# A change to a kernel

A Trainium2 kernel in raw Bass. Each change is traced through the code before it is run; then its result is given, and at the end why.

## The inputs

From the reference program:

~~~python
D_MODEL = 1024
BATCH = 1
SEQ = 256
DEPTH = 2
D_FF = 2816
NORM_EPS = 1e-6
HY_WIDTH = D_MODEL // 4
HY_ORDER = 2
HY_SHORT = 3
HY_BANDS = 16
HY_EMB = 1 + 2 * HY_BANDS
HY_FILTER_HIDDEN = 64
HY_FAST_DECAY_PCT = 0.3
HY_SLOW_DECAY_PCT = 1.5
HY_DECAY_TARGET = 1e-2
HY_DECAY_SHIFT = 0.0
HY_IN = (HY_ORDER + 1) * HY_WIDTH
MLA_HEADS = 4
MLA_QK_NOPE = 128
MLA_QK_ROPE = 64
MLA_V_HEAD = 128
MLA_Q_LORA = D_MODEL // 4
MLA_KV_LORA = D_MODEL // 8
MLA_WIDTH = MLA_HEADS * MLA_V_HEAD
ROPE_BASE = 10000.0
Q_BLOCK = 128
GLA_HEADS = 4
GLA_WIDTH = D_MODEL // 4
GLA_KEY = GLA_WIDTH // 2
GLA_DK = GLA_KEY // GLA_HEADS
GLA_DV = GLA_WIDTH // GLA_HEADS
GLA_GATE_RANK = 16
GLA_GATE_NORM = 16.0
GLA_CHUNK = 64
MIX_WIDTH = HY_WIDTH + MLA_WIDTH + GLA_WIDTH
IN_SPLITS = (HY_IN, MLA_Q_LORA, MLA_KV_LORA, MLA_QK_ROPE, GLA_KEY, GLA_KEY, GLA_WIDTH, GLA_GATE_RANK, GLA_GATE_RANK, GLA_WIDTH)
IN_WIDTH = sum(IN_SPLITS)
kernel_name = 'hybrid_hyena_mla_gla_macaron_encoder'
~~~

The reference program's inputs, by name, type and shape:

~~~text
x: float32 [1, 256, 1024]
ffn1_norm: float32 [2, 1024]
ffn1_w_gate: float32 [2, 1024, 2816]
ffn1_w_up: float32 [2, 1024, 2816]
ffn1_w_down: float32 [2, 2816, 1024]
mix_norm: float32 [2, 1024]
w_in: float32 [2, 1024, 2016]
hy_conv_w: float32 [2, 3, 768]
hy_conv_b: float32 [2, 768]
hy_filt_w1: float32 [2, 33, 64]
hy_filt_b1: float32 [2, 64]
hy_filt_freq1: float32 [2, 64]
hy_filt_w2: float32 [2, 64, 64]
hy_filt_b2: float32 [2, 64]
hy_filt_freq2: float32 [2, 64]
hy_filt_w3: float32 [2, 64, 1024]
hy_skip: float32 [2, 2, 256]
hy_out_norm: float32 [2, 256]
mla_q_norm: float32 [2, 256]
mla_w_uq: float32 [2, 256, 768]
mla_kv_norm: float32 [2, 128]
mla_w_ukv: float32 [2, 128, 1024]
mla_out_norm: float32 [2, 512]
gla_w_gate_fwd: float32 [2, 16, 128]
gla_b_gate_fwd: float32 [2, 128]
gla_w_gate_bwd: float32 [2, 16, 128]
gla_b_gate_bwd: float32 [2, 128]
gla_head_norm: float32 [2, 64]
w_out: float32 [2, 1024, 1024]
ffn2_norm: float32 [2, 1024]
ffn2_w_gate: float32 [2, 1024, 2816]
ffn2_w_up: float32 [2, 1024, 2816]
ffn2_w_down: float32 [2, 2816, 1024]
final_norm: float32 [1024]
~~~

## The kernel

This version passes the check below. Parts that the changes do not touch are left out, as marked.

~~~python
from contextlib import ExitStack
import math
import numpy as np
import concourse.bass as bass
from concourse import mybir
F32 = mybir.dt.float32
F32R = mybir.dt.float32r
U8 = mybir.dt.uint8
ACT = mybir.ActivationFunctionType
ALU = mybir.AluOpType
AX = mybir.AxisListType
P = 128
SEQ, D, FF, DEPTH = 256, 1024, 2816, 2
T = SEQ // P
KD = D // P
CH = FF // 256
RING = 3
SLOT = 4 * 512
FFN_SLOTS = 3 * CH
MIX = FFN_SLOTS
MIX_SLOTS = 15
FFN2 = MIX + MIX_SLOTS
SLOTS = FFN2 + FFN_SLOTS
S_G3, S_G2, S_G1, S_G4, S_UQN, S_UQR, S_UKV, S_WO = (MIX + n for n in (0, 2, 4, 6, 8, 9, 10, 11))
assert SLOTS % RING == 0 and CH % 2 == 1
HYW, HYE, HYF = 256, 33, 64
H, DN, DR, DV = 4, 128, 64, 128
GDK, GDV = 32, 64
LEVELS = 8
EPS = 1e-6
MLA_SCALE = float(DN + DR) ** -0.5
(C_G1, C_GM, C_G2, C_QN, C_KVN, C_GO, C_W0, C_W1, C_W2, C_CB, C_BG, C_FB1, C_FF1, C_FB2, C_FF2,
 NPAR) = np.cumsum([0, 8, 8, 8, 2, 1, 8, 6, 6, 6, 6, 2, 1, 1, 1, 1]).tolist()
I_D, I_CQ, I_M, I_H, I_G, I_EPS, I_POW, NCST = (128 + np.cumsum([0, 2, 4, 2, 2, 8, 8, 8])).tolist()
# ... lines 35 to 37 left out
TWO_PI_A, TWO_PI_B = 6.28125, 2029.0 / 2 ** 20
TWO_PI_C = 2 * math.pi - TWO_PI_A - TWO_PI_B
ROUND = 1.5 * 2 ** 23
PI_F = 3.1415925
Y_TILES = [(0, 1), (2, 3), (4, 5), (6, 7)]
Y_BANKS = [5, 4, 5, 4]
TAP_BANKS = [5, 6, 4, 7]
X_BANKS = [0, 2, 1, 3]
NORMS = 3
TURNS = 4
LINKS = {"dve": 26, "pool": 49, "act": 2, "pool_end": 4}
class Mark:
    def __init__(self, sem, per):
        self.sem, self.per = sem, per
    def at(self, l, v=1):
        return l * self.per + v
def pos(n):
    return (n + 1) % RING
def build(nc, x_d, w_d, par_d, cst_d, fil_d, gate_d, dft_d, rope_d, mask_d, fin_d, out_d):
    with ExitStack() as ctx:
        def sb(name, shape, dt=F32):
            return ctx.enter_context(nc.sbuf_tensor(name, shape, dt))
        def mark(name, per):
            return Mark(ctx.enter_context(nc.semaphore(name)), per)
        raw = [sb(f"w_raw{i}", [P, 4, 512]) for i in range(RING)]
        WH = [sb(f"w_high{i}", [P, 4, 512], F32R) for i in range(RING)]
        WL = [sb(f"w_low{i}", [P, 4, 512], F32R) for i in range(RING)]
        x = sb("x", [P, T, D])
        xn = sb("x_normed", [P, T, D])
        XB = sb("xT_split", [P, KD, 2, SEQ], F32R)
        XH, XL = XB[:, :, 0, :], XB[:, :, 1, :]
        sg = sb("silu_gate", [P, 2, SEQ])
        hid = sb("hidden", [P, 2, SEQ])
        HHB = [sb(f"hT_high{i}", [P, 2, SEQ], F32R) for i in range(2)]
        HLB = [sb(f"hT_low{i}", [P, 2, SEQ], F32R) for i in range(2)]
        HH, HL = HHB[0], HLB[0]
        diag = sb("diag_rstd", [P, T, P])
        row = diag[:].rearrange("p t n -> p (t n)")
        KVH = sb("kvT_high", [P, SEQ], F32R)
        KVL = sb("kvT_low", [P, SEQ], F32R)
        par_next = sb("par_next", [P, DEPTH, NPAR])
        par = sb("par", [P, NPAR])
# ... lines 80 to 87 left out
        KA = sb("filter_re", [P, 2, 512])
        KI = sb("filter_im", [P, 2, 512])
        scratch = sb("mixer_scratch", [P, 16896])
        cols = [0]
        def view(*dims, at=None):
            n = int(np.prod(dims))
            a = cols[0] if at is None else at
            if at is None:
                cols[0] += n
            v = scratch[:, a:a + n]
            if len(dims) == 2:
                v = v.rearrange("p (a b) -> p a b", b=dims[1])
            if len(dims) == 3:
                v = v.rearrange("p (a b c) -> p a b c", b=dims[1], c=dims[2])
            return v
        QN, QR, KN = view(H, SEQ), view(2, SEQ), view(H, SEQ)
        VM = view(T, H * DV)
        PE_ = view(H, SEQ)
        PT = view(2, H, P)
        AD = view(H, T, P)
        AC = view(H, T, P)
        Y = view(4, SEQ)
        TT = view(4, SEQ)
        ODD = TT.rearrange("p (a b) n -> p a (b n)", b=2)
        filter_cols = cols[0]
        KR = view(2, SEQ)
        QK = view(2, SEQ)
        G = view(4, SEQ)
        Z = scratch[:, cols[0]:cols[0] + 4 * SEQ].rearrange("p (a b c) -> p a b c", a=2, b=2)
        QKL = [view(2, SEQ), view(2, SEQ), sb("level_qk2", [P, 2, SEQ])[:], sb("level_qk3", [P, 2, SEQ])[:]]
        VG, RG = view(T, 256), view(T, 256)
        C = view(4, SEQ)
        NV = view(3, T, 256)
        KT = view(2, T, DR)
        assert cols[0] <= 16896, cols[0]
        part, both = NV[:, 0], NV[:, 1]
        XG = [v.rearrange("p a b -> p (a b)") for v in (Y, TT)]
        fil = scratch[:, 0:NFIL]
        at = NFIL
        H1, H2 = view(SEQ, at=at), view(SEQ, at=at + SEQ)
        ARG, TURN = view(SEQ, at=at + 2 * SEQ), view(SEQ, at=at + 3 * SEQ)
        HW = view(2, T, 512, at=at + 4 * SEQ)
        HS = view(T, 512, at=at + 4 * SEQ + 2048)
        HD = view(T, 512, at=at + 4 * SEQ + 3072)
        assert at + 4 * SEQ + 4096 <= filter_cols
        PS = ctx.enter_context(nc.psum_tensor("psum", [P, 8, 512], F32))
# ... lines 134 to 136 left out
        quarter = [mark(f"first_quarter{i}", 0) for i in range(8)]
        s_qh, s_ql, s_col = mark("quarter_high", 0), mark("quarter_low", 0), mark("spare_column", 0)
        s_hi, s_lo, s_used = mark("slot_high", SLOTS), mark("slot_low", SLOTS), mark("slot_used", SLOTS)
        s_par, s_mask, s_kz = mark("params_copied", 1), mark("masks_made", 0), mark("k_rope_zeros", 0)
        s_fil1, s_fil = mark("filter_mlp_landed", 16), mark("filter_pack_landed", 48)
        s_x = mark("x_updated", 4 * NORMS)
        s_ss, s_rstd, s_dg = mark("squares_summed", 4 * NORMS), mark("rstd", 2 * NORMS), mark("rstd_diagonal", 2)
        s_rm, s_rc = mark("rstd_row", 2), mark("rstd_row_copied", 2)
        s_sum = mark("bank_summed", 3 * NORMS)
        s_tr, s_xh, s_xl = (mark(n, 4 * TURNS) for n in ("turned", "turned_high", "turned_low"))
        s_part, s_both = mark("part_copied", 4 * CH), mark("parts_added", 4 * CH)
        s_gn, s_silu, s_h, s_hh, s_hl = (mark(n, 4 * CH) for n in ("gate_normed", "silu", "hidden_done", "hT_high_done", "hT_low_done"))
        s_gain, s_xg, s_y, s_ya, s_out = (mark(n, 0) for n in ("final_gain", "x_gained", "final_normed", "final_quarter_normed", "out_landed"))
        f_rd = mark("filter_mm_read", 2)
        f_mm, f_arg, f_sin = mark("filter_mm", 2), mark("sine_argument", 2), mark("sine", 2)
        f_w3, f_hw, f_hs = mark("filter_taps", 4), mark("taps_windowed", 4), mark("taps_summed", 1)
        k_mm, k_oc, k_ev = mark("filter_dft", 4), mark("filter_odd_copied", 2), mark("filter_spectrum", 2)
        c_base, c_conv, c_tr, c_nat = mark("conv_centre", 6), mark("conv_done", 6), mark("conv_turned", 3), mark("conv_natural", 3)
        g_qk, g_in, g_z, g_az = mark("gla_qk", 1), mark("gate_in", 1), mark("gate_mm", 1), mark("gate_logits", 1)
# ... lines 156 to 173 left out
        def linker(e, name):
            linked[name] = 0
            def link(l, ins):
                linked[name] += 1
                ins.then_inc(chain[name].sem, 1)
                e.wait_ge(chain[name].sem, chain[name].at(l, linked[name]))
            return link
        def hold(e, name):
            e.sem_inc(s_step[name].sem, 1)
        def used(l, n):
            return s_used.at(l, n + RING + 1)
        def parts(j):
            return [(t, n) for t in range(T) for n in range(2)] if j == 1 else [(t, n) for n in range(2) for t in range(T)]
        def rstd_col(j, t):
            return st[:, T_R + 2 * (j % NORMS) + t:T_R + 2 * (j % NORMS) + t + 1]
        def filled(v, n):
            if not isinstance(n, int):
                return v[:]
            return v[:, 0:2, 0:256] if n == S_UQR else v[:, 0:2, :] if n in (S_UQN, S_UKV) else v[:]
        def halves(v):
            return v.rearrange("p (t m) -> p t m", t=T)
        def in_order(v):
            return halves(v)
        def by_parity(v):
            return v.rearrange("p (m t) -> p t m", t=T)
        block = ctx.enter_context(nc.Block())
        @block.sync
        def _(e):
            def fetch(n, p):
                src = w_d[bass.ds(n, 1), :, :].rearrange("s p n -> (s p) n")
                e.dma_start(raw[p][:].rearrange("p a b -> p (a b)"), src).then_inc(landed[p].sem, 16)
            def stream(first, last):
                with e.Fori(first, last) as i:
                    for u in range(RING):
                        e.wait_ge(s_lo.sem, (i - 1) * RING + u + 1)
                        fetch(i * RING + u, pos(u))
            def half_x(n, m):
                c = slice(n * 512, (n + 1) * 512)
                e.dma_start(x[:, :, c], x_d[:, c].rearrange("(t p) n -> p t n", t=T)).then_inc(m.sem, 16)
            def part(n, q):
                e.dma_start(raw[pos(n)][:, q, :], w_d[n, :, q * 512:(q + 1) * 512]).then_inc(quarter[4 * n + q].sem, 16)
# ... lines 215 to 235 left out
        def _(e):
# ... lines 237 to 240 left out
            def rstd(l, m, v, src, dst, inv, n, done):
                e.wait_ge(m.sem, m.at(l, v))
                a, b = st[:, src:src + n], st[:, dst:dst + n]
                link(l, e.tensor_tensor(b, a, cst[:, inv:inv + n], ALU.mult))
                link(l, e.tensor_tensor(b, b, cst[:, I_EPS:I_EPS + n], ALU.add))
                e.tensor_tensor(b, b, cst[:, I_POW:I_POW + n], ALU.pow).then_inc(done.sem, 1)
            def x_rstd(l, j, link=link, ll=None):
                ll = l if ll is None else ll
                for t in range(T):
                    r = rstd_col(j, t)
                    for n in range(2):
                        e.wait_ge(s_ss.sem, s_ss.at(l, 4 * j + parts(j).index((t, n)) + 1))
                        s = st[:, T_SS + 2 * t + n:T_SS + 2 * t + n + 1]
                        if n == 0:
                            link(ll, e.tensor_tensor(r, s, cst[:, I_D:I_D + 1], ALU.add))
                        else:
                            link(ll, e.tensor_tensor(r, r, s, ALU.add))
                    e.tensor_tensor(r, r, cst[:, I_POW:I_POW + 1], ALU.pow).then_inc(s_rstd.sem, 1)
            def levels(l, b):
                B = 1 << b
# ... lines 261 to 263 left out
                sb_, pf, sf, pb_ = g
                def add(to, side, of, oside, i, last=False):
                    o = of[:, :, oside, i:i + 1].to_broadcast([P, n, B])
                    return e.tensor_tensor(to[:, :, side, :], to[:, :, side, :], o, ALU.add)
                link(l, add(sf, 0, pf, 1, B - 1))
                link(l, add(pb_, 1, sb_, 0, 0))
                link(l, add(pf, 1, pf, 0, B - 1))
                add(sb_, 0, sb_, 1, 0).then_inc(g_gu.sem, 1)
            with e.Fori(0, DEPTH) as l:
                e.wait_ge(s_xh.sem, s_xh.at(l, 2))
                for rows_, a, b in ((HYF, F_Z, F_SKIP), (P, F_WIN, F_Z), (1, F_SKIP, NFIL)):
                    src = fil_d[bass.ds(l, 1), 0:rows_, a:b].rearrange("s p n -> (s p) n")
                    e.dma_start(fil[0:rows_, a:b], src).then_inc((s_fil1 if a == F_Z else s_fil).sem, 16)
                e.dma_start(wg[64:96, :, :].rearrange("p a b -> p (a b)"), gate_d[bass.ds(l, 1), :, :].rearrange("s p n -> (s p) n")).then_inc(s_fil.sem, 16)
                x_rstd(l, 0)
                x_rstd(l, 1)
                for o in range(2):
                    for p in range(T):
                        e.wait_ge(f_hw.sem, f_hw.at(l, o * 2 + p + 1))
                        a, b = HW[:, o, p, 0:256], HW[:, o, p, 256:512]
                        link(l, e.tensor_tensor(HS[:, p, o * 256:(o + 1) * 256], a, b, ALU.add))
                        link(l, e.tensor_tensor(HD[:, p, o * 256:(o + 1) * 256], a, b, ALU.subtract))
                e.tensor_tensor(HS[0:1, 0, :], HS[0:1, 0, :], fil[0:1, F_SKIP:F_SKIP + 512], ALU.add).then_inc(f_hs.sem, 1)
                rstd(l, q_ss, 1, T_S4, T_R4, I_CQ, 4, q_r)
# ... lines 288 to 292 left out
                levels(l, 3)
                levels(l, 4)
                levels(l, 5)
                rstd(l, h_sq, 2, T_SH, T_RH, I_H, 2, h_r)
                levels(l, 6)
                rstd(l, a_sq, 2, T_SM, T_RM, I_M, 2, a_r)
                rstd(l, g_s8, 1, T_S8, T_R8, I_G, 8, g_r8)
                x_rstd(l, 2)
                e.wait_ge(s_par1.sem, 16)
                e.wait_ge(s_xl.sem, s_xl.at(l, 4 * TURNS))
                hold(e, "pool")
                e.tensor_copy(par[:], par_next[:, bass.ds(l, 1), :].rearrange("p a b -> p (a b)")).then_inc(s_par.sem, 1)
            x_rstd(DEPTH, 0, linker(e, "pool_end"), 0)
        @block.scalar
        def _(e):
            link = linker(e, "act")
            e.dma_start(cst[:], cst_d).then_inc(s_cst.sem, 16)
            e.dma_start(par[:], par_d[:, 0:NPAR]).then_inc(s_par0.sem, 16)
            e.dma_start(par_next[:].rearrange("p a b -> p (a b)"), par_d[:, NPAR:]).then_inc(s_par1.sem, 16)
            def hi(l, n, occ=None):
                p, k = (pos(n), n // RING + 1) if occ is None else occ
                e.wait_ge(landed[p].sem, l * landed[p].per + k * 16)
                e.wait_ge(s_used.sem, l * SLOTS + n + 1)
                e.activation(filled(WH[p], n), filled(raw[p], n), ACT.Copy).then_inc(s_hi.sem, 1)
            def hi_part(n, q):
                e.wait_ge(quarter[4 * n + q].sem, 16)
                e.activation(WH[pos(n)][:, q, :], raw[pos(n)][:, q, :], ACT.Copy).then_inc((s_qh if q < 3 else s_hi).sem, 1)
            def squares(l, j):
                for i, (t, n) in enumerate(parts(j)):
                    c = T_SS + 2 * t + n
                    if l == 0 and j == 0:
                        e.wait_ge((s_in0, s_in1)[n].sem, 16)
                    else:
                        e.wait_ge(s_x.sem, s_x.at(l, 4 * j + 1 + i))
                    e.activation(xn[:, t, n * 512:(n + 1) * 512], x[:, t, n * 512:(n + 1) * 512], ACT.Square,
                                 accum_out=st[:, c:c + 1]).then_inc(s_ss.sem, 1)
            def turned_high(l, j, g, bank, tiles, col, by=in_order):
                e.wait_ge(s_tr.sem, s_tr.at(l, 4 * j + g + 1))
                for n, k in enumerate(tiles):
                    r = e.activation(by(XH[:, k, :]), halves(PS[:, bank, n * SEQ:(n + 1) * SEQ]), ACT.Copy, scale=par[:, col + k:col + k + 1])
                r.then_inc(s_xh.sem, 1)
            def norm(l, turn, col, slot):
                hi(l, slot)
                squares(l, 1)
                for g in range(4):
                    turned_high(l, turn, g, g, (2 * g, 2 * g + 1), col)
                hi(l, slot + 1)
            def turned(l, j, turn, col, slot):
                e.wait_ge(s_par.sem, s_par.at(l))
                for g in range(4):
                    turned_high(l, turn, g, X_BANKS[g], (2 * g, 2 * g + 1), col)
                    if l == 0 and slot == 0:
                        hi_part(0, g)
                if l == 0 and slot == 0:
                    for q in range(4):
                        hi_part(1, q)
                else:
                    hi(l, slot + 1)
                squares(l, j)
            def rstd_row(l, f):
                e.wait_ge(s_rm.sem, s_rm.at(l, f + 1))
                e.activation(row, PS[:, 0, 0:SEQ], ACT.Copy, scale=float(D) ** 0.5).then_inc(s_rc.sem, 1)
            def part_copy(l, q, f, slot):
                e.wait_ge(s_used.sem, used(l, slot))
                e.activation(part, PS[:, 4 + 2 * f:6 + 2 * f, SEQ:2 * SEQ], ACT.Copy).then_inc(s_part.sem, 1)
            def silu(l, q, f):
                e.wait_ge(s_gn.sem, s_gn.at(l, 2 * q + f + 1))
                e.activation(sg[:, f, :], hid[:, f, :], ACT.Silu).then_inc(s_silu.sem, 1)
            def ht_high(l, q, f, pr):
                e.wait_ge(s_h.sem, s_h.at(l, 2 * q + f + 1))
                e.activation(HHB[pr][:, f, :], hid[:, f, :], ACT.Copy).then_inc(s_hh.sem, 1)
            def sine(l, n, dst):
                e.wait_ge(f_arg.sem, f_arg.at(l, n + 1))
                e.activation(dst[0:HYF], ARG[0:HYF], ACT.Sin).then_inc(f_sin.sem, 1)
            def ffn(l, f, base, j, turn, col):
                if f:
                    hi(l, base)
# ... lines 370 to 376 left out
                def chunk(c, pr):
                    q = f * CH + (c - 1)
                    for h in range(2):
                        if c is not first:
                            part_copy(l, q, h, base + 3 * c - 4 + h)
                        silu(l, q, h)
                        if c is first and h == 0:
                            part_copy(l, q, 1, base + 1)
                        if c is not first:
                            hi(l, base + 3 * c - 1 + h, (pos(base + 2 + h), base // RING + c - 1 + (2 + h) // RING + 1))
                        ht_high(l, q, h, 1 - pr)
                    hi(l, base + 3 * c + 1, (pos(base + 1), base // RING + c + 1))
# ... lines 389 to 404 left out
            def copy(dst, src, m=None, **kw):
                r = e.activation(dst, src, ACT.Copy, **kw)
                if m is not None:
                    r.then_inc(m.sem, 1)
            def conv_centre(tile, bank, dst):
                e.activation(C[:, dst, :], PS[:, bank, 0:SEQ], ACT.Identity, scale=par[:, C_W1 + tile:C_W1 + tile + 1],
                             bias=par[:, C_CB + tile:C_CB + tile + 1]).then_inc(c_base.sem, 1)
            def natural(l, n, which, bank):
                e.wait_ge(c_tr.sem, c_tr.at(l, n))
                copy(NV[:, which].rearrange("p a b -> p (a b)"), PS[:, bank, :], c_nat)
            def filter_odd(l, part):
                e.wait_ge(k_mm.sem, k_mm.at(l, 2 * part + 1))
                copy(ODD[:, part], PS[:, 7, :], k_oc)
            def spectrum_odd(l, o, bank):
                e.wait_ge(h_u.sem, h_u.at(l, 2 * o + 1))
                copy(ODD[:, 0], PS[:, bank, :], h_oc)
            def level_exp(l, b):
                B = 1 << b
# ... lines 423 to 433 left out
            def blocks_keep(l, b, bank):
                B = 1 << b
                e.wait_ge(g_ls.sem, g_ls.at(l, b + 2))
                for i in range(P // B):
                    rows_, c = slice(i * B, (i + 1) * B), (i ^ 1) * B
                    r = e.activation(AD[rows_, :, :, c:c + B], PS[rows_, bank:bank + 4, 0:256].rearrange("p h (t c) -> p h t c", t=T)[:, :, :, c:c + B], ACT.Copy)
                r.then_inc(g_la.sem, 1)
            def probs(l, s):
                e.wait_ge(a_mx.sem, a_mx.at(l, s + 1))
                if s:
                    e.wait_ge(a_pt.sem, a_pt.at(l, s))
                for h in range(H):
                    c = T_MX + 4 * s + h
                    r = e.activation(PE_[:, h, :], PS[:, 4 + 2 * s + h // 2, (h % 2) * SEQ:(h % 2 + 1) * SEQ], ACT.Exp,
                                     scale=MLA_SCALE, bias=st[:, c:c + 1], accum_out=st[:, T_RS + 4 * s + h:T_RS + 4 * s + h + 1])
                r.then_inc(a_p.sem, 1)
            def probs_turned(l, s):
                e.wait_ge(a_pt.sem, a_pt.at(l, s + 1))
                if s:
                    e.wait_ge(a_o.sem, a_o.at(l, s))
                copy(PT.rearrange("p a h c -> p (a h c)"), PS[:, 4 + 2 * s:6 + 2 * s, :], a_pte)
# ... lines 455 to 472 left out
                def values_out(t):
                    e.wait_ge(s_used.sem, used(l, S_G4 + 1))
                    copy(VG[:, t, :], PS[:, 5 + t, 0:256])
                    copy(RG[:, t, :], PS[:, 5 + t, 256:512], g_vr)
                def attended_squares(s):
                    e.wait_ge(a_oe.sem, a_oe.at(l, s + 1))
                    e.activation(TT[:, 2 * s:2 * s + 2, :].rearrange("p a b -> p (a b)"), xn[:, s, 256:768], ACT.Square,
                                 accum_out=st[:, T_SM + s:T_SM + s + 1]).then_inc(a_sq.sem, 1)
# ... lines 481 to 571 left out
            e.wait_ge(s_xg.sem, 4)
            e.activation(xn[:, 1, c], XG[1][:, c], ACT.Copy, scale=rstd_col(0, 1)).then_inc(s_ya.sem, 1)
            e.wait_ge(s_ya.sem, 1)
            e.dma_start(out_d[P:2 * P, c], xn[:, 1, c]).then_inc(s_out.sem, 16)
        @block.vector
        def _(e):
            link = linker(e, "dve")
            gain = C.rearrange("p a b -> p (a b)")
            def lo(l, n, p=None):
                p = pos(n) if p is None else p
                e.wait_ge(s_hi.sem, s_hi.at(l, n + 1))
                e.tensor_tensor(filled(WL[p], n), filled(raw[p], n), filled(WH[p], n).bitcast(F32), ALU.subtract).then_inc(s_lo.sem, 1)
            def lo_part(n, q):
                e.wait_ge(*((s_qh.sem, 3 * n + q + 1) if q < 3 else (s_hi.sem, n + 1)))
                e.tensor_tensor(WL[pos(n)][:, q, :], raw[pos(n)][:, q, :], WH[pos(n)][:, q, :].bitcast(F32),
                                ALU.subtract).then_inc((s_ql if q < 3 else s_lo).sem, 1)
            def turned_low(l, j, g, bank, tiles, col, by=in_order):
                e.wait_ge(s_xh.sem, s_xh.at(l, 4 * j + g + 1))
                for n, k in enumerate(tiles):
                    r = e.scalar_tensor_tensor(out=by(XL[:, k, :]), in0=halves(PS[:, bank, n * SEQ:(n + 1) * SEQ]), scalar=par[:, col + k:col + k + 1],
                                               in1=by(XH[:, k, :].bitcast(F32)), op0=ALU.mult, op1=ALU.subtract)
                r.then_inc(s_xl.sem, 1)
            def diagonal(l, t):
                e.wait_ge(s_rstd.sem, s_rstd.at(l, 2 + t + 1))
                e.tensor_scalar(diag[:, t, :], ident, rstd_col(1, t), float(D) ** 0.5, ALU.mult, ALU.mult).then_inc(s_dg.sem, 1)
            def norm_low(l, turn, col, banks=range(4)):
                for g in range(4):
                    turned_low(l, turn, g, banks[g], (2 * g, 2 * g + 1), col)
            def add_parts(l, q, f):
                e.wait_ge(s_part.sem, s_part.at(l, 2 * q + f + 1))
                e.tensor_tensor(both, PS[:, 4 + 2 * f:6 + 2 * f, 0:SEQ], part, ALU.add).then_inc(s_both.sem, 1)
            def gate_normed(l, q, f):
                e.wait_ge(s_both.sem, s_both.at(l, 2 * q + f + 1))
                e.tensor_tensor(hid[:, f, :], both[:, 0, :], row, ALU.mult).then_inc(s_gn.sem, 1)
            def gate(l, q, f, pr):
                e.wait_ge(s_silu.sem, s_silu.at(l, 2 * q + f + 1))
                e.scalar_tensor_tensor(out=hid[:, f, :], in0=both[:, 1, :], scalar=0.5 * float(D) ** 0.5, in1=sg[:, f, :],
                                       op0=ALU.mult, op1=ALU.mult).then_inc(s_h.sem, 1)
            def ht_low(l, q, f, pr):
                e.wait_ge(s_hh.sem, s_hh.at(l, 2 * q + f + 1))
                e.tensor_tensor(HLB[pr][:, f, :], hid[:, f, :], HHB[pr][:, f, :].bitcast(F32), ALU.subtract).then_inc(s_hl.sem, 1)
            def update(l, slot, j):
                for i, (t, n) in enumerate(parts(j + 1)):
# ... lines 615 to 623 left out
                    if l == DEPTH - 1 and j == 2:
# ... lines 625 to 627 left out
                        e.tensor_tensor(XG[t][:, c], x[:, t, c], gain[:, c], ALU.mult).then_inc(s_xg.sem, 1)
            def argument(l, n, bank, b, f):
                e.wait_ge(f_mm.sem, f_mm.at(l, n + 1))
                a, t = ARG[0:HYF], TURN[0:HYF]
                e.tensor_scalar(a, PS[0:HYF, bank, 0:SEQ], par[0:HYF, b:b + 1], par[0:HYF, f:f + 1], ALU.add, ALU.mult).then_inc(f_rd.sem, 1)
                e.wait_ge(f_rd.sem, f_rd.at(l, n + 1))
                link(l, e.tensor_scalar(t, a, 1 / (2 * math.pi), ROUND, ALU.mult, ALU.add))
                link(l, e.tensor_scalar(t, t, -ROUND, None, ALU.add))
                for c in (TWO_PI_A, TWO_PI_B, TWO_PI_C):
                    link(l, e.scalar_tensor_tensor(out=a, in0=t, scalar=-c, in1=a, op0=ALU.mult, op1=ALU.add))
                e.tensor_scalar(a, a, PI_F, -PI_F, ALU.min, ALU.max).then_inc(f_arg.sem, 1)
            def ffn(l, f, base, j, turn, col):
                if l == 0 and f == 0:
                    for g in range(4):
# ... lines 642 to 693 left out
                update(l, base + FFN_SLOTS - 1, 2 * f)
            def taps(l, n, tile, bank, dst):
                e.wait_ge(c_base.sem, c_base.at(l, n))
                link(l, e.scalar_tensor_tensor(out=C[:, dst, 1:SEQ], in0=PS[:, bank, 0:SEQ - 1], scalar=par[:, C_W0 + tile:C_W0 + tile + 1],
                                               in1=C[:, dst, 1:SEQ], op0=ALU.mult, op1=ALU.add))
                e.scalar_tensor_tensor(out=C[:, dst, 0:SEQ - 1], in0=PS[:, bank, 1:SEQ], scalar=par[:, C_W2 + tile:C_W2 + tile + 1],
                                       in1=C[:, dst, 0:SEQ - 1], op0=ALU.mult, op1=ALU.add).then_inc(c_conv.sem, 1)
            def level_qk(l, b):
                e.wait_ge(g_e.sem, g_e.at(l, b + 1))
                if b >= 4:
                    e.wait_ge(g_ls.sem, g_ls.at(l, b - 2))
                e.tensor_tensor(QKL[b % 4], QK, sg[:], ALU.mult).then_inc(g_lq.sem, 1)
            def level_keep(l, b, bank=0):
                e.wait_ge(g_ls.sem, g_ls.at(l, b + 2))
                if b == 0:
                    e.wait_ge(g_la.sem, g_la.at(l, 1))
                hold(e, "dve")
                m = mask[:, b, :]
                m = bass.AP(m.tensor, m.offset, [m.ap[0], [0, H], [0, T], [1, P]])
                e.copy_predicated(AD, m, PS[:, bank:bank + 4, 0:256].rearrange("p h (t c) -> p h t c", t=T)).then_inc(g_la.sem, 1)
            def score_max(l, s):
                e.wait_ge(a_s.sem, a_s.at(l, s + 1))
                c = T_MX + 4 * s
                link(l, e.tensor_reduce(st[:, c:c + 4], PS[:, 4 + 2 * s:6 + 2 * s, :].rearrange("p b (h k) -> p (b h) k", h=2), AX.X, ALU.max))
                e.tensor_scalar(st[:, c:c + 4], st[:, c:c + 4], -MLA_SCALE, None, ALU.mult).then_inc(a_mx.sem, 1)
            def attended(l, s):
                e.wait_ge(a_o.sem, a_o.at(l, s + 1))
                a, b = T_RS + 4 * s, T_RR + 4 * s
                link(l, e.reciprocal(st[:, b:b + 4], st[:, a:a + 4]))
                r = st[:, b:b + 4]
                r = bass.AP(r.tensor, r.offset, [r.ap[0], [1, H], [0, DV]])
                e.tensor_tensor(xn[:, s, 256:768].rearrange("p (h d) -> p h d", h=H), PS[:, 4 + 2 * s, :].rearrange("p (h d) -> p h d", h=H),
                                r, ALU.mult).then_inc(a_oe.sem, 1)
            def spectrum(l, part, dst):
                e.wait_ge(k_mm.sem, k_mm.at(l, 2 * part + 2))
                e.wait_ge(k_oc.sem, k_oc.at(l, part + 1))
                odd = ODD[:, part]
                e.tensor_tensor(dst[:, 0, :], PS[:, 4, :], odd, ALU.add)
                e.tensor_tensor(dst[:, 1, :], PS[:, 4, :], odd, ALU.subtract).then_inc(k_ev.sem, 1)
            def join(l, o, b):
                e.wait_ge(h_u.sem, h_u.at(l, 2 * o + 2))
                e.wait_ge(h_oc.sem, h_oc.at(l, o + 1))
                if o:
                    e.wait_ge(h_inv.sem, h_inv.at(l, o))
                even, odd = PS[:, b, :].rearrange("p (c n) -> p c n", c=2), TT[:, 0:2, :]
                e.tensor_tensor(C[:, 0:2, :], even, odd, ALU.add)
                e.tensor_tensor(C[:, 2:4, :], even, odd, ALU.subtract).then_inc(h_pr.sem, 1)
            def pairs(v):
                return v.rearrange("p (j c) n -> p j c n", c=2)
            def multiply(l, o):
                def both(k):
                    return bass.AP(k.tensor, k.offset + o * 256, [k.ap[0], [512, 2], [0, 2], [1, 256]])
                e.wait_ge(h_pr.sem, h_pr.at(l, o + 1))
                e.tensor_tensor(pairs(Y), pairs(C), both(KA[:]), ALU.mult)
                link(l, e.tensor_tensor(pairs(TT), pairs(C), both(KI[:]), ALU.mult))
            def combine(l):
                y, t = pairs(Y), pairs(TT)
                e.tensor_tensor(y[:, :, 0, :], y[:, :, 0, :], t[:, :, 1, :], ALU.subtract)
                link(l, e.tensor_tensor(y[:, :, 1, :], y[:, :, 1, :], t[:, :, 0, :], ALU.add))
            def fold(l):
                e.tensor_tensor(C[:, 0:2, :], Y[:, 0:2, :], Y[:, 2:4, :], ALU.add)
                e.tensor_tensor(C[:, 2:4, :], Y[:, 0:2, :], Y[:, 2:4, :], ALU.subtract).then_inc(h_y.sem, 1)
            def gated(l, o, b):
                e.wait_ge(h_inv.sem, h_inv.at(l, o + 1))
                if o == 0:
                    e.wait_ge(c_nat.sem, c_nat.at(l, 3))
                dst = NV[:, 0] if o == 0 else xn[:, :, 0:256]
                e.tensor_tensor(dst, PS[:, b, :].rearrange("p (t n) -> p t n", t=T), NV[:, 1 + o], ALU.mult).then_inc(h_z.sem, 1)
# ... lines 762 to 764 left out
            for l in range(DEPTH):
# ... lines 766 to 770 left out
                def window(o, p):
                    e.wait_ge(f_w3.sem, f_w3.at(l, o * 2 + p + 1))
                    e.tensor_tensor(HW[:, o, p, :], PS[:, TAP_BANKS[o * 2 + p], :], fil[:, F_WIN + p * 512:F_WIN + (p + 1) * 512],
                                    ALU.mult).then_inc(f_hw.sem, 1)
# ... lines 775 to 810 left out
                e.scalar_tensor_tensor(out=KVL[:], in0=PS[:, 6, 0:SEQ], scalar=par[:, C_KVN:C_KVN + 1],
                                       in1=KVH[:].bitcast(F32), op0=ALU.mult, op1=ALU.subtract).then_inc(q_lo.sem, 1)
                lo(l, S_G4 + 1)
                e.wait_ge(g_ln.sem, g_ln.at(l))
# ... lines 815 to 818 left out
                def rp(n, a, b):
                    r = rope[:, n, :, a:b]
                    return bass.AP(r.tensor, r.offset, [r.ap[0], [DR, T], [0, H], [1, b - a]])
# ... lines 822 to 893 left out
        def _(e):
            e.sem_inc(s_used.sem, RING)
            e.wait_ge(s_cst.sem, 16)
            def passes(out, ah, al, bh, bl, start, stop):
                e.matmul(out, ah, bh, start=start, stop=False)
                e.matmul(out, ah, bl, start=False, stop=False)
                return e.matmul(out, al, bh, start=False, stop=stop)
            def split_passes(out, ah, al, k):
                e.matmul(out, ah, XB[:, k, :, :], start=k == 0, stop=False)
                return e.matmul(out[:, 0:SEQ], al, XH[:, k, :], start=False, stop=k == KD - 1)
            def turn_group(l, j, g, bank, tiles):
                for n, k in enumerate(tiles):
                    for t in range(T):
                        r = e.transpose(PS[:, bank, n * SEQ + t * P:n * SEQ + (t + 1) * P], xn[:, t, k * P:(k + 1) * P], ident)
                r.then_inc(s_tr.sem, 1)
            def norm(l):
                for t in range(T):
                    e.wait_ge(s_dg.sem, s_dg.at(l, t + 1))
                    for k in range(KD):
                        if t == 0 and k == 6:
                            e.wait_ge(s_x.sem, s_x.at(l, 8))
                        r = e.matmul(PS[:, k // 2, (k % 2) * SEQ + t * P:(k % 2) * SEQ + (t + 1) * P], x[:, t, k * P:(k + 1) * P], diag[:, t, :],
                                     start=True, stop=True)
                        if t == 1 and k % 2:
                            r.then_inc(s_tr.sem, 1)
            def turn_x(l, j):
                for g in range(4):
                    if l == 0 and j == 0:
                        e.wait_ge((s_in0 if g < 2 else s_in1).sem, 16)
                    else:
                        e.wait_ge(s_x.sem, s_x.at(l, 4 * j + (2 if g < 2 else 4)))
                    for n in range(2):
                        k = 2 * g + n
                        for t in range(T):
                            r = e.transpose(PS[:, X_BANKS[g], n * SEQ + t * P:n * SEQ + (t + 1) * P], x[:, t, k * P:(k + 1) * P], ident)
                    r.then_inc(s_tr.sem, 1)
            def rstd_row(l, j, f):
                for t in range(T):
                    e.wait_ge(s_rstd.sem, s_rstd.at(l, 2 * j + t + 1))
                    r = e.matmul(PS[:, 0, t * P:(t + 1) * P], rstd_col(j, t).to_broadcast([P, P]), ident, start=True, stop=True)
                r.then_inc(s_rm.sem, 1)
            def x_tile(l, turn, k, first):
                if first and k % 2 == 0:
                    e.wait_ge(s_xl.sem, s_xl.at(l, 4 * turn + k // 2 + 1))
            def rows(l, turn, n, half, width, banks, inc=None):
                p = pos(n)
                e.wait_ge(s_lo.sem, s_lo.at(l, n + 1))
                for t in range(T):
                    for kk in range(4):
                        k = half * 4 + kk
                        x_tile(l, turn, k, t == 0)
                        r = passes(PS[:, banks[t], 0:width], XH[:, k, t * P:(t + 1) * P], XL[:, k, t * P:(t + 1) * P],
                                   WH[p][:, kk, 0:width], WL[p][:, kk, 0:width], k == 0, k == KD - 1)
                    if inc is not None and t == 0:
                        r.then_inc(inc.sem, 1)
                return r
            def columns(l, turn, n, half, tiles):
                p = pos(n)
                e.wait_ge(s_lo.sem, s_lo.at(l, n + 1))
                for kk in range(4):
                    k = half * 4 + kk
                    x_tile(l, turn, k, True)
                    for c, b in tiles:
                        r = passes(PS[:, b, 0:SEQ], WH[p][:, kk, c:c + P], WL[p][:, kk, c:c + P], XH[:, k, :], XL[:, k, :], k == 0, k == KD - 1)
                return r
            def down(l, n, p, q, pr, first, last, f):
                e.wait_ge(s_lo.sem, s_lo.at(l, n + 1))
                if first:
# ... lines 962 to 973 left out
                r.then_inc(s_used.sem, 1)
            def gate_up(l, turn, n, p, half, pr, first):
                whole = not (l == 0 and first and turn == 0)
                if whole:
# ... lines 978 to 986 left out
                r.then_inc(s_used.sem, 1)
            def filter_mm(l, n, w, src, rows_, bank):
                if n == 0:
                    e.wait_ge(s_fil1.sem, s_fil1.at(l, 16))
                else:
                    e.wait_ge(f_sin.sem, f_sin.at(l, n))
                hold(e, "pe")
                e.matmul(PS[0:HYF, bank, 0:SEQ], fil[0:rows_, w:w + HYF], src[0:rows_], start=True, stop=True).then_inc(f_mm.sem, 1)
            def taps_mm(l, o):
                for p in range(T):
                    e.matmul(PS[:, TAP_BANKS[o * 2 + p], :], H2[0:HYF, p * P:(p + 1) * P], fil[0:HYF, F_W3 + o * 512:F_W3 + (o + 1) * 512],
                             start=True, stop=True).then_inc(f_w3.sem, 1)
            def ffn(l, f, base, j, turn):
                turn_x(l, j)
                gate_up(l, turn, base, pos(base), 0, 0, True)
# ... lines 1002 to 1004 left out
                rstd_row(l, j, f)
                def chunk(c, pr, first=False):
                    q = f * CH + (c - 1)
                    e.wait_ge(s_both.sem, s_both.at(l, 2 * q + 1))
                    gate_up(l, turn, base + 3 * c - 1, pos(base + 2), 0, pr, False)
                    if f == 0 and first:
                        filter_mm(l, 1, F_W2, H1, HYF, 3)
                    e.wait_ge(s_both.sem, s_both.at(l, 2 * q + 2))
                    gate_up(l, turn, base + 3 * c, pos(base), 1, pr, False)
                    down(l, base + 3 * c + 1, pos(base + 1), q, 1 - pr, first, False, f)
# ... lines 1015 to 1020 left out
                down(l, base + FFN_SLOTS - 1, pos(base + FFN_SLOTS - 1), f * CH + last, last % 2, False, True, f)
            def level_scores(l, b, bank=0):
                if b >= 0:
                    e.wait_ge(g_lq.sem, g_lq.at(l, b + 1))
                    e.wait_ge(g_la.sem, g_la.at(l, b + 1))
                qk = QK if b < 0 else QKL[b % 4]
                for t in range(T):
                    o = t if b < LEVELS - 1 else 1 - t
                    for h in range(H):
                        r = e.matmul(PS[:, bank + h, t * P:(t + 1) * P], qk[32 * h:32 * h + 32, 1, t * P:(t + 1) * P],
                                     qk[32 * h:32 * h + 32, 0, o * P:(o + 1) * P], start=True, stop=True)
                r.then_inc(g_ls.sem, 1)
            def hy_dft(l, o, b):
                for p in (1, 0):
                    for part in range(2):
                        r = e.matmul(PS[:, b + p, part * 256:(part + 1) * 256], dft[:, p, part * P:(part + 1) * P], NV[:, 0, p, :], start=True, stop=True)
                    r.then_inc(h_u.sem, 1)
            def filter_dft(l, part):
                for p in (1, 0):
                    e.matmul(PS[:, (4, 7)[p], :], dft[:, p, part * P:(part + 1) * P], (HS, HD)[part][:, p, :],
                             start=True, stop=True).then_inc(k_mm.sem, 1)
            def hy_inverse(l, o, b, halves=range(T)):
                e.wait_ge(h_y.sem, h_y.at(l, o + 1))
                for t in halves:
                    for part in range(2):
                        r = e.matmul(PS[:, b, t * 256:(t + 1) * 256], idft[:, 2 * t + part, :], C[:, 2 * t + part, :], start=(part == 0), stop=(part == 1))
                return r
            def scores(l, s, heads=range(H)):
                for h in heads:
                    out = PS[:, 4 + 2 * s + h // 2, (h % 2) * SEQ:(h % 2 + 1) * SEQ]
                    e.matmul(out, QN[:, h, s * P:(s + 1) * P], KN[:, h, :], start=True, stop=False)
                    r = e.matmul(out, QR[:, h // 2, s * P:(s + 1) * P], KR[:, h % 2, :], start=False, stop=True)
                return r
            def turn_probs(l, s):
                e.wait_ge(a_p.sem, a_p.at(l, s + 1))
                for k in range(T):
                    for h in range(H):
                        r = e.transpose(PS[:, 4 + 2 * s + k, h * P:(h + 1) * P], PE_[:, h, k * P:(k + 1) * P], ident)
                r.then_inc(a_pt.sem, 1)
            def attend(l, s):
                e.wait_ge(a_pte.sem, a_pte.at(l, s + 1))
                for h in range(H):
                    for k in range(T):
                        r = e.matmul(PS[:, 4 + 2 * s, h * P:(h + 1) * P], PT[:, k, h, :], VM[:, k, h * P:(h + 1) * P], start=(k == 0), stop=(k == T - 1))
                r.then_inc(a_o.sem, 1)
            def turn_conv(l, dst, bank):
                for t in range(T):
                    for j in range(2):
                        r = e.transpose(PS[:, bank, t * 256 + j * P:t * 256 + (j + 1) * P], by_parity(C[:, dst + j, :])[:, t, :], ident)
                r.then_inc(c_tr.sem, 1)
            def project(l, g, t, i, m):
                p, k = pos(S_WO + g), Y_TILES[g][i]
                r = passes(PS[:, t * 2 + m, :], XH[:, k, t * P:(t + 1) * P], XL[:, k, t * P:(t + 1) * P],
                           WH[p][:, 2 * i + m, :], WL[p][:, 2 * i + m, :], g == 0 and i == 0, g == 3 and i == 1)
                if g == 3 and i == 1 and t * m == 0:
                    r.then_inc(s_sum.sem, 1)
                return r
            for l in range(DEPTH):
# ... lines 1079 to 1117 left out
                def keys(heads):
                    p = pos(S_UKV)
                    for h in heads:
                        r = passes(PS[:, (4, 1)[h // 2], (h % 2) * SEQ:(h % 2 + 1) * SEQ], WH[p][:, 0, h * P:(h + 1) * P],
                                   WL[p][:, 0, h * P:(h + 1) * P], KVH[:], KVL[:], True, True)
                    return r
                def value(t, bank):
                    p = pos(S_UKV)
                    return passes(PS[:, bank, :], KVH[:, t * P:(t + 1) * P], KVL[:, t * P:(t + 1) * P], WH[p][:, 1, :], WL[p][:, 1, :], True, True)
# ... lines 1127 to 1197 left out
                attend(l, 0)
                level_scores(l, 4)
                turn_probs(l, 1)
                e.wait_ge(h_yy.sem, h_yy.at(l, 1))
                turn_group(l, 2, 0, Y_BANKS[0], Y_TILES[0])
                level_scores(l, 5)
                attend(l, 1)
                e.wait_ge(g_la.sem, g_la.at(l, 7))
                e.wait_ge(s_lo.sem, s_lo.at(l, S_WO + 1))
                e.wait_ge(s_xl.sem, s_xl.at(l, 9))
                for m in range(2):
                    project(l, 0, 0, 0, m)
                e.wait_ge(a_oe.sem, a_oe.at(l, 2))
                level_scores(l, 6, 4)
                for m in range(2):
                    project(l, 0, 0, 1, m)
                level_scores(l, 7, 4)
                for m in range(2):
                    project(l, 0, 1, 0, m)
# ... lines 1217 to 1221 left out
                project(l, 0, 1, 1, 1).then_inc(s_used.sem, 1)
                for s in range(T):
                    for h in range(H):
                        for t in range(T):
                            a = AD[:, h, s, :] if t == s else AC[:, h, t, :]
                            r = e.matmul(PS[:, 7, s * 256 + h * GDV:s * 256 + (h + 1) * GDV], a, VG[:, t, h * GDV:(h + 1) * GDV],
                                         start=(t == 0), stop=(t == T - 1))
                r.then_inc(g_o.sem, 1)
                e.wait_ge(s_lo.sem, s_lo.at(l, S_WO + 2))
                e.wait_ge(s_xl.sem, s_xl.at(l, 10))
                for t, m in parts(2):
                    for i in range(2):
                        r = project(l, 1, t, i, m)
                r.then_inc(s_used.sem, 1)
                e.wait_ge(g_y.sem, g_y.at(l, 1))
                turn_group(l, 2, 3, Y_BANKS[3], Y_TILES[3])
                e.wait_ge(s_lo.sem, s_lo.at(l, S_WO + 3))
                e.wait_ge(s_xl.sem, s_xl.at(l, 11))
                for t, m in parts(2):
                    for i in range(2):
                        r = project(l, 2, t, i, m)
                r.then_inc(s_used.sem, 1)
                e.wait_ge(s_lo.sem, s_lo.at(l, S_WO + 4))
                e.wait_ge(s_xl.sem, s_xl.at(l, 12))
                for t, m in parts(2):
                    for i in range(2):
                        r = project(l, 3, t, i, m)
                r.then_inc(s_used.sem, 1)
                ffn(l, 1, FFN2, 2, 3)
        assert linked == LINKS, linked
N_IN = 3
def ffn_slots(gate, up, down):
    out, last = [], None
    for c in range(CH):
        at = slice(c * 256, (c + 1) * 256)
        for half in range(2):
            r = slice(at.start + half * P, at.start + (half + 1) * P)
            a = np.stack([gate[:, r].reshape(KD, P, P), up[:, r].reshape(KD, P, P)], 2)
            out.append(a.transpose(1, 0, 2, 3).reshape(P, SLOT))
        if last is not None:
            out.append(last)
        last = down[at].reshape(2, P, D).transpose(1, 0, 2).reshape(P, SLOT)
    return out + [last]
def mix_slots(w_in, w_uq, w_ukv, w_out):
    def two(cols):
        w = np.zeros((D, 512), np.float32)
        at = 0
        for a, b in cols:
            w[:, at:at + b - a] = w_in[:, a:b]
            at += b - a
        w = w.reshape(2, 4, P, 512).transpose(0, 2, 1, 3)
        return [w[0].reshape(P, SLOT), w[1].reshape(P, SLOT)]
    def one(parts):
        w = np.zeros((P, 4, 512), np.float32)
        for n, a in enumerate(parts):
            w[:, n, :a.shape[1]] = a
        return [w.reshape(P, SLOT)]
# ... lines 1279 to 1325 left out
def kernel(**inputs):
# ... lines 1327 to 1332 left out
    slots, par = [], np.zeros((P, DEPTH + 1, NPAR), f32)
# ... lines 1334 to 1338 left out
        def tiles(v):
            return v.reshape(-1, P).T
# ... lines 1341 to 1367 left out
    args = [nc.dram_tensor(n, v.shape, _mybir.dt.from_np(v.dtype), kind="ExternalInput").ap() for n, v in arrays.items()]
    args.append(nc.dram_tensor("out_0_dram", (SEQ, D), F32, kind="ExternalOutput").ap())
# ... lines 1370 to 1373 left out
~~~

## The check

Each version is built for the chip and then run in the instruction-level simulator with its race detector on. The run must end, and the outputs must be finite and agree with the reference within bounds. A version can fail by a data race, a semaphore race, a deadlock, NaN or inf, wrong values, a read of memory that it has not written, or a refusal by the build. The simulator fills memory that was never written with NaN and refuses most reads of bytes that still belong to an earlier tile.

## Change 1, to the kernel above

~~~diff
--- before.py
+++ after.py
@@ -143,7 +143,7 @@
         s_ss, s_rstd, s_dg = mark("squares_summed", 4 * NORMS), mark("rstd", 2 * NORMS), mark("rstd_diagonal", 2)
         s_rm, s_rc = mark("rstd_row", 2), mark("rstd_row_copied", 2)
         s_sum = mark("bank_summed", 3 * NORMS)
-        s_tr, s_xh, s_xl = (mark(n, 4 * TURNS) for n in ("turned", "turned_high", "turned_low"))
+        s_tr, s_xh, s_xl = (mark(n, m * TURNS) for n, m in (("turned", 4), ("turned_high", KD), ("turned_low", KD)))
         s_part, s_both = mark("part_copied", 4 * CH), mark("parts_added", 4 * CH)
         s_gn, s_silu, s_h, s_hh, s_hl = (mark(n, 4 * CH) for n in ("gate_normed", "silu", "hidden_done", "hT_high_done", "hT_low_done"))
         s_gain, s_xg, s_y, s_ya, s_out = (mark(n, 0) for n in ("final_gain", "x_gained", "final_normed", "final_quarter_normed", "out_landed"))
@@ -270,7 +270,7 @@
                 link(l, add(pf, 1, pf, 0, B - 1))
                 add(sb_, 0, sb_, 1, 0).then_inc(g_gu.sem, 1)
             with e.Fori(0, DEPTH) as l:
-                e.wait_ge(s_xh.sem, s_xh.at(l, 2))
+                e.wait_ge(s_xh.sem, s_xh.at(l, 4))
                 for rows_, a, b in ((HYF, F_Z, F_SKIP), (P, F_WIN, F_Z), (1, F_SKIP, NFIL)):
                     src = fil_d[bass.ds(l, 1), 0:rows_, a:b].rearrange("s p n -> (s p) n")
                     e.dma_start(fil[0:rows_, a:b], src).then_inc((s_fil1 if a == F_Z else s_fil).sem, 16)
@@ -299,7 +299,7 @@
                 rstd(l, g_s8, 1, T_S8, T_R8, I_G, 8, g_r8)
                 x_rstd(l, 2)
                 e.wait_ge(s_par1.sem, 16)
-                e.wait_ge(s_xl.sem, s_xl.at(l, 4 * TURNS))
+                e.wait_ge(s_xl.sem, s_xl.at(l, KD * TURNS))
                 hold(e, "pool")
                 e.tensor_copy(par[:], par_next[:, bass.ds(l, 1), :].rearrange("p a b -> p (a b)")).then_inc(s_par.sem, 1)
             x_rstd(DEPTH, 0, linker(e, "pool_end"), 0)
@@ -329,8 +329,7 @@
             def turned_high(l, j, g, bank, tiles, col, by=in_order):
                 e.wait_ge(s_tr.sem, s_tr.at(l, 4 * j + g + 1))
                 for n, k in enumerate(tiles):
-                    r = e.activation(by(XH[:, k, :]), halves(PS[:, bank, n * SEQ:(n + 1) * SEQ]), ACT.Copy, scale=par[:, col + k:col + k + 1])
-                r.then_inc(s_xh.sem, 1)
+                    e.activation(by(XH[:, k, :]), halves(PS[:, bank, n * SEQ:(n + 1) * SEQ]), ACT.Copy, scale=par[:, col + k:col + k + 1]).then_inc(s_xh.sem, 1)
             def norm(l, turn, col, slot):
                 hi(l, slot)
                 squares(l, 1)
@@ -586,11 +585,10 @@
                 e.tensor_tensor(WL[pos(n)][:, q, :], raw[pos(n)][:, q, :], WH[pos(n)][:, q, :].bitcast(F32),
                                 ALU.subtract).then_inc((s_ql if q < 3 else s_lo).sem, 1)
             def turned_low(l, j, g, bank, tiles, col, by=in_order):
-                e.wait_ge(s_xh.sem, s_xh.at(l, 4 * j + g + 1))
                 for n, k in enumerate(tiles):
-                    r = e.scalar_tensor_tensor(out=by(XL[:, k, :]), in0=halves(PS[:, bank, n * SEQ:(n + 1) * SEQ]), scalar=par[:, col + k:col + k + 1],
-                                               in1=by(XH[:, k, :].bitcast(F32)), op0=ALU.mult, op1=ALU.subtract)
-                r.then_inc(s_xl.sem, 1)
+                    e.wait_ge(s_xh.sem, s_xh.at(l, KD * j + 2 * g + n + 1))
+                    e.scalar_tensor_tensor(out=by(XL[:, k, :]), in0=halves(PS[:, bank, n * SEQ:(n + 1) * SEQ]), scalar=par[:, col + k:col + k + 1],
+                                           in1=by(XH[:, k, :].bitcast(F32)), op0=ALU.mult, op1=ALU.subtract).then_inc(s_xl.sem, 1)
             def diagonal(l, t):
                 e.wait_ge(s_rstd.sem, s_rstd.at(l, 2 + t + 1))
                 e.tensor_scalar(diag[:, t, :], ident, rstd_col(1, t), float(D) ** 0.5, ALU.mult, ALU.mult).then_inc(s_dg.sem, 1)
@@ -933,8 +931,8 @@
                     r = e.matmul(PS[:, 0, t * P:(t + 1) * P], rstd_col(j, t).to_broadcast([P, P]), ident, start=True, stop=True)
                 r.then_inc(s_rm.sem, 1)
             def x_tile(l, turn, k, first):
-                if first and k % 2 == 0:
-                    e.wait_ge(s_xl.sem, s_xl.at(l, 4 * turn + k // 2 + 1))
+                if first:
+                    e.wait_ge(s_xl.sem, s_xl.at(l, KD * turn + k + 1))
             def rows(l, turn, n, half, width, banks, inc=None):
                 p = pos(n)
                 e.wait_ge(s_lo.sem, s_lo.at(l, n + 1))
@@ -1204,7 +1202,7 @@
                 attend(l, 1)
                 e.wait_ge(g_la.sem, g_la.at(l, 7))
                 e.wait_ge(s_lo.sem, s_lo.at(l, S_WO + 1))
-                e.wait_ge(s_xl.sem, s_xl.at(l, 9))
+                e.wait_ge(s_xl.sem, s_xl.at(l, 18))
                 for m in range(2):
                     project(l, 0, 0, 0, m)
                 e.wait_ge(a_oe.sem, a_oe.at(l, 2))
@@ -1228,7 +1226,7 @@
                                          start=(t == 0), stop=(t == T - 1))
                 r.then_inc(g_o.sem, 1)
                 e.wait_ge(s_lo.sem, s_lo.at(l, S_WO + 2))
-                e.wait_ge(s_xl.sem, s_xl.at(l, 10))
+                e.wait_ge(s_xl.sem, s_xl.at(l, 20))
                 for t, m in parts(2):
                     for i in range(2):
                         r = project(l, 1, t, i, m)
@@ -1236,13 +1234,13 @@
                 e.wait_ge(g_y.sem, g_y.at(l, 1))
                 turn_group(l, 2, 3, Y_BANKS[3], Y_TILES[3])
                 e.wait_ge(s_lo.sem, s_lo.at(l, S_WO + 3))
-                e.wait_ge(s_xl.sem, s_xl.at(l, 11))
+                e.wait_ge(s_xl.sem, s_xl.at(l, 22))
                 for t, m in parts(2):
                     for i in range(2):
                         r = project(l, 2, t, i, m)
                 r.then_inc(s_used.sem, 1)
                 e.wait_ge(s_lo.sem, s_lo.at(l, S_WO + 4))
-                e.wait_ge(s_xl.sem, s_xl.at(l, 12))
+                e.wait_ge(s_xl.sem, s_xl.at(l, 24))
                 for t, m in parts(2):
                     for i in range(2):
                         r = project(l, 3, t, i, m)
~~~

### Trace

1. The hunks in order.
   - Marks: `s_tr` stays at 4*TURNS = 16 per layer; `s_xh` and `s_xl` go from 16 to KD*TURNS = 32.
   - Pool, loop head: the `s_xh` wait goes from value 2 to 4, before the DMAs into `fil`.
   - Pool, tail: the `s_xl` wait goes from 16 to 32, before `par` is overwritten.
   - ACT `turned_high`: one increment of `s_xh` per tile instead of one per pair; it reads a half bank and writes `XH[:, k, :]`.
   - DVE `turned_low`: the group wait moves into the loop, one `s_xh` wait and one `s_xl` increment per tile; it reads the same bank and writes `XL[:, k, :]`.
   - PE `x_tile`: a wait for each k instead of each even k.
   - PE, output projection: the waits 9, 10, 11, 12 become 18, 20, 22, 24.

2. Counting. `turned_high` is called for g = 0..3 with two tiles each, so a turn gives 8 increments and four turns give 32. This equals the new `per`. With l = 1 and turn 0, the first tile waits for 1*32 + 0 + 0 + 0 + 1 = 33, and layer 0 ends at 32. The last tile of turn 3 in layer 1 is 32 + 24 + 6 + 1 + 1 = 64. `s_xl` gets the same totals from `turned_low`. `s_tr` still gets one increment per group: `r.then_inc(s_tr.sem, 1)` in `turn_x`, `turn_group` and `norm`, and `s_tr.at(l, 4 * j + g + 1)` is unchanged. The arithmetic agrees.

3. Do the constant waits name the same events? Pool's old value 2 was groups 0 and 1 of turn 0, which is four tiles, so 4. Old 16 was the whole layer, now 32. Old 9 was turn 2, group 0: 16 + 2 = 18 now. Old 10, 11 and 12 were groups 1, 2 and 3: 20, 22, 24. All match. `x_tile` at turn 1, k = 5 waits for 8 + 6 = 14, the increment of tile 5 itself. At turn 3, k = 7 it waits for 24 + 8 = 32. No PE read of `XL` precedes its write. `XH` tile k is covered too, since DVE waits for ACT's tile k before it writes `XL` tile k.

4. Could different increments meet one wait? `s_xh` is incremented by ACT only and `s_xl` by DVE only, and the Trainium skill's PSUM page gives ScalarE and VectorE strictly FIFO queues. Value n stands for the n-th tile. No clear is added. No circular wait appears either: DVE's tile n needs ACT's tile n, and ACT's tile n+1 needs nothing from DVE inside a group. Semaphore race and deadlock both close on these printed lines.

5. Bank reuse by PE. `Y_BANKS` is [5, 4, 5, 4], so `turn_group(l, 2, 3, ...)` writes bank 4, last used by group 1. The PE queue has waited for `s_xl` at 20, which is both low tiles of group 1, and each of those follows its ACT read. Bank 4 is free of both readers. The lines that issue groups 1 and 2 are partly left out, so nothing is claimed there. Is an increment of group 0 now available too early? 18 is still the second tile, so no.

6. The inside of one group, run by hand. Take l = 0, turn 0, g = 0, `X_BANKS[0]` = 0, tiles (0, 1). After `s_tr` reaches 1, ACT issues:
   - tile 0: reads PS bank 0, columns 0:256, writes `XH[:, 0]`, `s_xh` becomes 1;
   - tile 1: reads PS bank 0, columns 256:512, writes `XH[:, 1]`, `s_xh` becomes 2. There is no wait in front of it.

   DVE issues for n = 0: wait `s_xh` >= 1, then `scalar_tensor_tensor` with in0 = PS bank 0, columns 0:256, and in1 = `XH[:, 0]`. In the former version the DVE wait was met only by `r.then_inc` on the second activation, so both ACT reads of bank 0 had ended.

7. Question: what now orders DVE's read for tile 0 against ACT's read for tile 1? DVE's wait covers ACT's tile 0 only. ACT's tile 1 has no wait on `s_xl` or on anything else from DVE. The two instructions are therefore unordered, and ACT starts tile 1 just as DVE is released. The bytes differ (0:1024 against 1024:2048 of the bank's 2 KiB), and both are reads, so no data hazard exists by address. The bank is the same, however, and both span all 128 partitions, hence all four quadrants.

8. Does read against read count? The Trainium skill's page on PSUM states that two engines on one bank and quadrant at once raise `PSUM_COLLISION`, ScalarE read with VectorE read included, disjoint columns included, and that colliding readers mostly get wrong data. The check lists data races, and a PSUM bank conflict belongs with them. So the access pair of step 7 is a fault under that rule.

9. Does it recur? At turn 1, g = 2, `norm` on ACT reads bank 2 columns 256:512 for tile 5 while DVE is released at `s_xh` = 8 + 4 + 1 = 13 to read columns 0:256. At turn 2, the Y groups have the same shape if called through these helpers; most calls are left out. At turn 3, g = 3, bank 3, tile 7 on ACT meets tile 6 on DVE, released at 31. The pair occurs in every group that goes through these helpers.

10. How the neighbouring code treats shared banks. `taps` waits for `c_base` before its DVE reads of the bank that `conv_centre` reads; `add_parts` waits for `s_part` while ACT's `part_copy` takes the other columns, SEQ:2*SEQ, of the same banks. `spectrum` reads bank 4 while the odd half sits in bank 7. Each pair of readers is separated by a semaphore or by bank, which the new `turned_low` no longer does.

11. Operands. Each activation and each `scalar_tensor_tensor` keeps its operands; only one PSUM input is present. Attaching `then_inc` to more instructions is legal. `par` is overwritten only after `s_xl` at 32, which follows every `par[:, col + k]` read by these helpers. No NaN, unwritten read or build refusal follows from the diff.

12. Weighing. Counts, targets and lifetimes are consistent, so wrong values by a missed wait and a hang are unlikely. The fault that stands is ACT's second tile read beside DVE's first tile read in one PSUM bank, met first in turn 0, group 0, and repeated in later groups. The forecast is that the race detector reports a PSUM bank conflict; the remaining doubt is whether it counts two reads.

Verdict before the run: it fails with a data race (chance of passing: 17 in 100).

### Result

The version failed with a data race.

~~~text
PsumBankConflict: PSUM bank conflict (core 0): DVE READ(psum) and the earlier Activation READ(psum) both use PSUM bank 0, partitions 0-31, and nothing orders them: the earlier instruction is Activation instruction #6 and engine DVE is only synchronized with Activation instructions through #5.
Prior Instruction I-537 : ACT Activation out=[dt.float32r@xT_split_set+512:[[4096, 128], [1, 256]]] in=[dt.float32@psum_set+256:[[4096, 128], [1, 256]], 0, dt.float32@par_set+1:[[65, 128], [1, 1]], 0] func=ActivationFunctionType.Copy  update:S[turned_high]++1
Current Instruction I-1730 : DVE TensorScalarPtr wait:S[turned_high]>=1 out=[dt.float32r@xT_split_set+256:[[4096, 128], [1, 256]]] in=[dt.float32@psum_set:[[4096, 128], [1, 256]], dt.float32@par_set:[[65, 128], [1, 1]], dt.float32@xT_split_set:[[4096, 128], [1, 256]]] op0=AluOpType.mult reverse0=False op1=AluOpType.subtract reverse1=False apply_transpose=False is_tensor_scalar_addr=False is_scalar_tensor_tensor=True is_tensor_tensor_scan=False negate_second_output=False  update:S[turned_low]++1
~~~

## Trying a fix

Step 7 found it: ACT I-537 reads bank 0 from column 256 as Activation instruction #6; DVE I-1730 waits only for `turned_high` >= 1, hence #5. `turned_low` must wait for the pair's second ACT increment; its own increments can stay per tile.

~~~diff
--- before.py
+++ after.py
@@ -586,6 +586,6 @@
                                 ALU.subtract).then_inc((s_ql if q < 3 else s_lo).sem, 1)
             def turned_low(l, j, g, bank, tiles, col, by=in_order):
+                e.wait_ge(s_xh.sem, s_xh.at(l, KD * j + 2 * g + 2))
                 for n, k in enumerate(tiles):
-                    e.wait_ge(s_xh.sem, s_xh.at(l, KD * j + 2 * g + n + 1))
                     e.scalar_tensor_tensor(out=by(XL[:, k, :]), in0=halves(PS[:, bank, n * SEQ:(n + 1) * SEQ]), scalar=par[:, col + k:col + k + 1],
                                            in1=by(XH[:, k, :].bitcast(F32)), op0=ALU.mult, op1=ALU.subtract).then_inc(s_xl.sem, 1)
~~~

DVE now starts a group after both ACT reads, the former order; the first threshold is 2, the last 64, and ACT waits for no DVE tile inside a group, so no circle forms. The per-tile `x_tile` wait stays. The doubt is PE: after tile 0's low part it may write a bank that DVE still reads for tile 1. Turn 1 output banks are left out, so that conflict may have been hidden; passing is somewhat more likely. Chance of passing: 72 in 100.

The patched version passed the check.

The run confirms that one wait per group, on the pair's second `s_xh` increment, satisfies the check, and that the PE conflict which the forecast feared from the left-out turn 1 lines does not show; the patched version was not run on a chip. The patch cures the fault. It gives up the overlap of DVE's first tile with ACT's second. The `s_xh` increments stay per tile, though the printed waits use only even counts; `s_xl` and `x_tile` stay per tile.

## Why change 1 failed

The rule comes from the message and from the Trainium skill's PSUM page: two engines must not be on one bank and quadrant at once, reads and disjoint columns included. Before the change, `r.then_inc(s_xh.sem, 1)` stood behind both activations and DVE waited for it once per group. On a chip an overlap raises `PSUM_COLLISION`, and the page measured mostly wrong data for colliding readers, so a chip could give wrong values whenever the reads overlap; no version was run on one.

The trace in hindsight. Steps 6 to 8 decided it, and they hold. The recounts hold too: 32 increments per layer, 13 for turn 1 tile 4, 31 for turn 3 tile 6, and 18, 20, 22, 24 for the projection waits. The patched version keeps the counts of both `s_xh` and `s_xl`, which supports steps 2 and 3. The failure settles the doubt of step 12: the detector does count two reads. Steps 5 and 9 lean partly on left-out calls for the Y groups and say so; the failure in turn 0 does not need them.

To carry over. When a semaphore between two engines is refined from one increment per PSUM bank to one per part of it, check that each of the producer's later accesses to that bank and quadrant is still ordered, before or after, against every access of the consumer to them, even when both only read disjoint columns.
